# A change to a kernel

A Trainium2 kernel in raw Bass. Each change is traced through the code before it is run; then its result is given, and at the end why.

## The inputs

From the reference program:

~~~python
D_MODEL = 1024
BATCH = 1
SEQ = 256
DEPTH = 1
EPS = 1e-6
ROPE_THETA = 10000.0
Q_BLOCK = 128
A_HEADS = 8
A_HEAD_DIM = 64
A_WIDTH = A_HEADS * A_HEAD_DIM
MOBA_BLOCK = 256
MOBA_TOPK = 3
B_HEADS = 8
B_NOPE = 64
B_ROPE = 32
B_QK = B_NOPE + B_ROPE
B_V = 64
B_Q_RANK = 384
B_KV_RANK = 256
B_WIDTH = B_HEADS * B_V
D_FF = 4 * D_MODEL
IN_SPLITS = (A_WIDTH, A_WIDTH, A_WIDTH, B_Q_RANK, B_KV_RANK, B_ROPE, D_MODEL, D_MODEL)
IN_WIDTH = sum(IN_SPLITS)
kernel_name = "hybrid_gated_moba_mla_block"
_drawn_inputs = setup_inputs
def setup_inputs(seed: int = 0) -> dict:
    key = jax.random.key(seed)
    ks = jax.random.split(key, 15)
    def dense(k, fan_in, shape):
        return jax.random.normal(k, shape, jnp.float32) * fan_in ** -0.5
    def gain(k, shape):
        return 1.0 + 0.02 * jax.random.normal(k, shape, jnp.float32)
    return {
        "x": jax.random.normal(ks[0], (BATCH, SEQ, D_MODEL), jnp.float32),
        "g_mix": gain(ks[1], (DEPTH, D_MODEL)),
        "w_in": dense(ks[2], D_MODEL, (DEPTH, D_MODEL, IN_WIDTH)),
        "b_gate": 0.02 * jax.random.normal(ks[3], (DEPTH, 2, D_MODEL), jnp.float32),
        "g_cq": gain(ks[4], (DEPTH, B_Q_RANK)),
        "w_q_up": dense(ks[5], B_Q_RANK, (DEPTH, B_Q_RANK, B_HEADS * B_QK)),
        "g_ckv": gain(ks[6], (DEPTH, B_KV_RANK)),
        "w_kv_up": dense(ks[7], B_KV_RANK, (DEPTH, B_KV_RANK, B_HEADS * (B_NOPE + B_V))),
        "w_o_a": dense(ks[8], A_WIDTH, (DEPTH, A_WIDTH, D_MODEL)),
        "w_o_b": dense(ks[9], B_WIDTH, (DEPTH, B_WIDTH, D_MODEL)),
        "w_out": dense(ks[10], D_MODEL, (DEPTH, D_MODEL, D_MODEL)),
        "g_mlp": gain(ks[11], (DEPTH, D_MODEL)),
        "w_ff1": dense(ks[12], D_MODEL, (DEPTH, D_MODEL, D_FF)),
        "w_ff2": dense(ks[13], D_FF, (DEPTH, D_FF, D_MODEL)),
        "g_final": gain(ks[14], (D_MODEL,)),
    }
def setup_inputs(seed=0):
    import zlib
    import numpy as np
    out = dict(_drawn_inputs(seed))
    spreads = {}
    factors = {'g_mix': 8.0, 'b_gate': 8.0, 'g_cq': 8.0, 'g_ckv': 8.0, 'g_mlp': 9.054, 'g_final': 8.278}
    for name, (base, spread) in spreads.items():
        noise = np.random.default_rng([zlib.crc32(name.encode()), seed]).standard_normal(out[name].shape)
        drawn = base * np.exp(spread * noise) if base else spread * noise
        out[name] = jnp.asarray(drawn.astype(out[name].dtype))
    for name, factor in factors.items():
        out[name] = (out[name] * factor).astype(out[name].dtype)
    return out
~~~

## The kernel

This version passes the check below. Parts that the changes do not touch are left out, as marked.

~~~python
from contextlib import ExitStack
import numpy as np
import concourse.bass as bass
from concourse import mybir
F32 = mybir.dt.float32
F32R = mybir.dt.float32r
BF16 = mybir.dt.bfloat16
ALU = mybir.AluOpType
ACT = mybir.ActivationFunctionType
AX_X = mybir.AxisListType.X
P = 128
SEQ, D = 256, 1024
TT = SEQ // P
KT = D // P
A_HEADS, A_DIM = 8, 64
A_WIDTH = A_HEADS * A_DIM
B_HEADS, B_NOPE, B_ROPE, B_V = 8, 64, 32, 64
B_QK = B_NOPE + B_ROPE
Q_RANK, KV_RANK = 384, 256
# ... lines 20 to 26 left out
QUART = 256
HALF = 512
COL_QA, COL_KA, COL_VA = 0, A_WIDTH, 2 * A_WIDTH
COL_CQ = 3 * A_WIDTH
# ... lines 31 to 52 stand in the diff
UNITS = U_FF + 4 * FF_CHUNKS
AHEAD = SLOTS - 1
GROUPS = [(path, t, range(h + odd, h + (8 >> t), 2)) for path in range(2) for t in range(TT)
          for h in range(0, 8, 8 >> t) for odd in range(2)]
NG = len(GROUPS)
PAIRS = NG // 2
SCORE_SLOT = (3, 8, 12, 16, 21, 25)
TURN_SLOT = (7, 11, 15, 20, 24, 28)
VALUE_SLOT = (8, 12, 16, 21, 25, 29)
S_BANK = 4
O_GROUP = [max(g for g in range(NG) if GROUPS[g][:2] == (path, t)) for path in range(2) for t in range(TT)]
# ... lines 64 to 69 stand in the diff
REWARM = 4
X_PARTS = ((0, 0, KT), (1, 0, 4), (1, 4, KT))
G_BANK = 1
GLAT_BANK = 7
TURNED = tuple((t, k) for t in range(TT) for k in range(4))
X_BANK = {(0, 0): 4, (0, 1): 5, (0, 2): 2, (0, 3): 3, (1, 0): 4, (1, 1): 5, (1, 2): 3, (1, 3): 3}
X_COL = {(1, 3): P}
BOTH_BANK = {4: 6, 5: 7, 6: 2, 7: 2}
BOTH_READY = {4: 1, 5: 2, 6: 4, 7: 4}
ROW_BANK = (2, 3, 0, 1)
U_BANK = 4
# ... lines 81 to 94 left out
def hybrid_block(nc, x, g_mix, w_in, b_gate, g_cq, w_q_up, g_ckv, w_kv_up, w_o_a, w_o_b, w_out,
# ... lines 96 to 99 left out
    w_q_v = w_q_up[0].rearrange("(k p) n -> p k n", p=P)
    w_kv_v = w_kv_up[0].rearrange("(k p) n -> p k n", p=P)
# ... lines 102 to 104 left out
    with ExitStack() as ctx:
        def sb(name, shape, dt):
            return ctx.enter_context(nc.sbuf_tensor(name, shape, dt))
        def sem(name):
            return ctx.enter_context(nc.semaphore(name))
        raw = sb("raw", [P, SLOTS, SLOT_W], F32)
        whi = sb("whi", [P, SLOTS, SLOT_W], F32R)
        wlo = sb("wlo", [P, SLOTS, SLOT_W], F32R)
        xs = sb("xs", [P, TT, D], F32)
        xT_hi = sb("xT_hi", [P, KT, SEQ], F32R)
        xT_lo = sb("xT_lo", [P, KT, SEQ], F32R)
        lat_hi = sb("lat_hi", [P, 8, SEQ], F32R)
        lat_lo = sb("lat_lo", [P, 8, SEQ], F32R)
# ... lines 118 to 124 stand in the diff
        ident = sb("ident", [P, P], F32)
        ident_h = sb("ident_h", [P, P], BF16)
        causal = sb("causal", [P, P], BF16)
        warm = sb("warm", [P, P], BF16)
        grow = sb("grow", [KT, P], F32)
# ... lines 130 to 134 left out
        rstd = sb("rstd", [P, RSTD_COLS], F32)
# ... lines 136 to 138 left out
        with ExitStack() as mixer:
            gates = mixer.enter_context(nc.sbuf_tensor("gates", [P, TT, 2 * D], F32))
            v_a = mixer.enter_context(nc.sbuf_tensor("v_a", [P, TT, A_WIDTH], F32))
            v_b = mixer.enter_context(nc.sbuf_tensor("v_b", [P, TT, B_HEADS * B_V], F32))
            qkT_a = mixer.enter_context(nc.sbuf_tensor("qkT_a", [P, 2, 4, SEQ], F32))
# ... lines 144 to 147 left out
        ps = ctx.enter_context(nc.psum_tensor("ps", [P, 8, HALF], F32))
        N_MIX, N_CQ, N_CKV, N_MLP, N_FIN = 0, 2, 4, 6, 8
        R_QA, R_QB = 10, 12
        SSQ_MLP, SSQ_FIN = 6, 10
        cq_rows = gates[:, 1, 0:TT * Q_RANK].rearrange("p (t n) -> p t n", t=TT)
# ... lines 153 to 158 stand in the diff
        t24_hi, t24_lo = ([t[:, p, HALF:3 * HALF] for p in range(2)] for t in (t_hi, t_lo))
        left_hi_of = [lat_hi[:, 4 - 4 * p:8 - 4 * p, :].rearrange("p a b -> p (a b)") for p in range(2)]
        left_lo_of = [lat_lo[:, 4 - 4 * p:8 - 4 * p, :].rearrange("p a b -> p (a b)") for p in range(2)]
        left_raw = [rows[:, 2 * p:2 * p + 2, :].rearrange("p a b -> p (a b)") for p in range(2)]
# ... lines 163 to 179 left out
        raw_landed = [sem(f"raw_landed{s}") for s in range(SLOTS)]
# ... lines 181 to 183 left out
        whi_ready = sem("whi_ready")
        wlo_ready = sem("wlo_ready")
# ... lines 186 to 190 left out
        chunk_done = sem("chunk_done")
        act_read = sem("act_read")
        ssq_done = sem("ssq_done")
# ... lines 194 to 205 stand in the diff
        qk_turned = sem("qk_turned")
        qkT_ready = sem("qkT_ready")
        scored = sem("scored")
# ... lines 209 to 264 left out
        fin_rstd = sem("fin_rstd")
        gfin_ready = sem("gfin_ready")
        fin_part = sem("fin_part")
# ... lines 268 to 277 stand in the diff
                first, n, _ = UNITS_OF[c]
                if first <= u < first + n:
# ... lines 280 to 285 stand in the diff
                return mix_done, 3 + (u - U_OUT) // 2
            return (u_done, 2) if u < U_FF + 2 else (w2_used, u - U_FF - 1)
        def bcast(ap, n):
            return ap.unsqueeze(1).broadcast_to([P, n, ap.shape[-1]])
        def unit_source(u):
            for c in range(CHUNKS):
# ... lines 292 to 304 stand in the diff
            n, k = divmod(u - U_OUT, 2)
            return w_out_v[:, 4 * k:4 * k + 4, n * HALF:(n + 1) * HALF]
        def unit_width(u):
            if u >= U_FF:
# ... lines 309 to 314 stand in the diff
            def load_unit(u):
                s, src = u % SLOTS, unit_source(u)
                dst = raw[:, s, 0:unit_width(u)].rearrange("p (k n) -> p k n", k=src.shape[1])
                if u >= SLOTS:
                    sp.wait_ge(wlo_ready, 2 * (u - SLOTS) + 2)
                sp.dma_start(dst, src).then_inc(raw_landed[s], 16)
            def load_first(u, k0, k1, landed):
                src = unit_source(u)
                dst = raw[:, u, 0:unit_width(u)].rearrange("p (k n) -> p k n", k=src.shape[1])
                sp.dma_start(dst[:, k0:k1, :], src[:, k0:k1, :]).then_inc(landed, 16)
            def load_x(i):
                t, cols = X_PARTS[i][0], slice(X_PARTS[i][1] * P, X_PARTS[i][2] * P)
                sp.dma_start(xs[:, t, cols], x_v[:, t, cols]).then_inc(x_landed[i], 16)
            def ff_slot(j):
                return raw[:, (U_FF + j) % SLOTS, :]
            def load_w1(c, p):
                if c == 1:
                    sp.wait_ge(wlo_ready, 2 * (U_FF + p) + 2)
                else:
                    sp.wait_ge(w1_lo, 2 * (2 * (c - 2) + p) + 2)
                cols = c * HALF + p * 256
# ... lines 336 to 380 left out
            for n in range(2):
                cols = slice(HALF + n * QUART, HALF + (n + 1) * QUART)
# ... lines 383 to 387 left out
        def _(pool):
# ... lines 389 to 402 left out
            pool.dma_start(tab_b[:, :, :, :], rope_b).then_inc(tab_landed, 16)
            n_var = [0]
            n_rstd = [0]
            def inverse_root(src, dst, w, width, rest=EPS):
# ... lines 407 to 410 left out
                pool.tensor_tensor(rstd[:, dst:dst + w], var[:, dst:dst + w], neg_half[:, 0:w],
                                   ALU.pow).then_inc(rstd_done, 1)
                n_rstd[0] += 1
                pool.wait_ge(rstd_done, n_rstd[0])
            def scaled(src, dst, factor):
# ... lines 416 to 429 stand in the diff
                pool.dma_start(gates[:, t, :], b_row.partition_broadcast(P)).then_inc(bias_landed, 16)
            pool.wait_ge(scored, NG // 2)
            pool.dma_start(g_mlp_row, g_mlp[0].partition_broadcast(P)).then_inc(grow_landed, 16)
            pool.dma_start(g_fin_row, g_final.partition_broadcast(P)).then_inc(grow_landed, 16)
            def sum_blocks(c, p):
                s = (U_FF + 2 + p) % SLOTS
                rows_of = w_ff2[0, c * HALF + p * 256:c * HALF + (p + 1) * 256, :].rearrange("(f p) n -> p f n", p=P)
                pool.wait_ge(raw_landed[s], 16 * ((U_FF + 2 + p) // SLOTS + 1 + c))
# ... lines 438 to 442 left out
            for t in range(TT):
                first = ssq[:, SSQ_MLP + 2 * t:SSQ_MLP + 2 * t + 1]
                pool.wait_ge(ssq_done, 6 + 2 * t + 1)
                pool.tensor_scalar(var[:, 10:11], first, 1.0 / D, EPS, ALU.mult, ALU.add).then_inc(var_done, 1)
# ... lines 447 to 460 left out
            pool.tensor_tensor(final_rows[:, 1, 0:HALF], xs[:, 1, 0:HALF], g_fin_row[:, 0:HALF],
                               ALU.mult).then_inc(fin_scaled, 1)
# ... lines 463 to 469 left out
        RSTD_MIX, RSTD_QA, RSTD_CQ, RSTD_QB, RSTD_CKV, RSTD_MLP, RSTD_FIN = 1, 2, 3, 4, 5, 6, 8
        @block.scalar
        def _(act):
            def copy(dst, src, scale=1.0):
                return nc.scalar.activation(dst, src, ACT.Copy, scale=scale)
            def high(u, h):
                s, w = u % SLOTS, unit_width(u) // 2
                if h == 0:
# ... lines 478 to 483 stand in the diff
                high(u, 1)
            def squares(src, n, col, junk):
                nc.scalar.activation(junk, src, ACT.Square, accum_out=ssq[:, col:col + 1]).then_inc(ssq_done, 1)
            def chunk(c, t):
                act.wait_ge(chunk_done, TT * c + t + 1)
# ... lines 489 to 529 stand in the diff
            act.wait_ge(gains_turned, 1)
            copy(gcol[:, 0:KT], ps[:, G_BANK, 0:KT]).then_inc(gcol_ready, 1)
            act.wait_ge(gcol_ready, 1)
            def x_high(t, k):
                act.wait_ge(x_turned, TURNED.index((t, 3 if t and k == 2 else k)) + 1)
                col = X_COL.get((t, k), 0)
# ... lines 536 to 541 left out
            def first_high(k):
                w = slice(k * Q_RANK, (k + 1) * Q_RANK)
                act.wait_ge((k_landed + [raw_landed[0]])[k], 16)
                copy(whi[:, 0, w], raw[:, 0, w]).then_inc(k_high[1] if k == 1 else whi_ready, 1)
# ... lines 546 to 577 left out
            for t in range(TT):
                copy(ckv_rows[:, t, :], chunk(CKV, t)[:, 0:KV_RANK],
                     rstd[:, N_MIX + t:N_MIX + t + 1]).then_inc(lat_rows, 1)
            act.wait_ge(lat_rows, 4)
# ... lines 582 to 585 left out
            copy(gcol[:, KT:KT + 5], ps[:, GLAT_BANK, 0:5]).then_inc(gcol_ready, 1)
            act.wait_ge(gcol_ready, 2)
            for k in range(5):
                if k % 2 == 0:
                    act.wait_ge(latT, k // 2 + 1)
                copy(lat_hi[:, k, :], ps[:, 4 + k // 2, (k % 2) * SEQ:(k % 2 + 1) * SEQ],
                     gcol[:, KT + k:KT + k + 1]).then_inc(latT_hi, 1)
            high_unit(8)
            high_unit(9)
            high_unit(10)
# ... lines 596 to 605 stand in the diff
            qkT_copy(3)
# ... lines 607 to 622 stand in the diff
                act.wait_ge(max_ready, g + 1)
                if g >= 2:
                    act.wait_ge(p_turned, g - 1)
                for i, h in enumerate(heads):
                    cols = slice(i * keys, (i + 1) * keys)
# ... lines 628 to 637 left out
            def oT_high(j):
                path, t = divmod(j, 2)
                act.wait_ge(pv_done, O_GROUP[j] + 1)
                copy(oT_hi[:, path, :, t * P:(t + 1) * P],
                     ps[:, O_BANK, :].rearrange("p (b s) -> p b s", b=4)).then_inc(oT_hi_done, 1)
            def pT_copy(g):
                act.wait_ge(p_turned, g + 1)
# ... lines 645 to 657 stand in the diff
                exps(2 * pair)
                exps(2 * pair + 1)
                high(U_GATE + AHEAD + 1 + pair, 0)
# ... lines 661 to 669 left out
            def turned_high(j, done, ready, t, half, scale=1.0):
                act.wait_ge(done, j + 1)
# ... lines 672 to 787 left out
            def final_act(t, n):
# ... lines 789 to 793 left out
                cols = slice(n * HALF, (n + 1) * HALF)
# ... lines 795 to 813 left out
        @block.vector
        def _(dve):
# ... lines 816 to 821 stand in the diff
            def low_unit(u):
                low(u, 0)
                low(u, 1)
            def chunk(c, t):
# ... lines 826 to 832 stand in the diff
                shape = dict(h=heads)
                a = tmp_a.rearrange("p (h n) -> p h n", **shape)
                b = tmp_b.rearrange("p (h n) -> p h n", **shape)
                cos, sin = bcast(tab[:, 0, t, :], heads), bcast(tab[:, 1, t, :], heads)
                nc.vector.scalar_tensor_tensor(out=a, in0=src, scalar=r, in1=cos, op0=ALU.mult, op1=ALU.mult)
                nc.vector.scalar_tensor_tensor(out=b[:, :, 0:half], in0=src[:, :, half:dim], scalar=r,
                                               in1=sin[:, :, 0:half], op0=ALU.mult, op1=ALU.mult)
                nc.vector.scalar_tensor_tensor(out=b[:, :, half:dim], in0=src[:, :, 0:half], scalar=r,
                                               in1=sin[:, :, half:dim], op0=ALU.mult,
# ... lines 842 to 847 stand in the diff
                    src = chunk(c, t).rearrange("p (h n) -> p h n", h=A_HEADS)
                    col = (N_MIX if c == KA else R_QA) + t
                    slot = 2 * (c - KA) + t
# ... lines 851 to 864 stand in the diff
                nc.vector.scalar_tensor_tensor(out=xT_lo[:, k, rows_of], in0=src, scalar=gcol[:, k:k + 1],
                                               in1=xT_hi[:, k, rows_of].bitcast(F32),
                                               op0=ALU.mult, op1=ALU.subtract).then_inc(xT_lo_done, 1)
            def x_low(t, k):
                col = X_COL.get((t, k), 0)
# ... lines 870 to 874 left out
            def first_low(k):
                w = slice(k * Q_RANK, (k + 1) * Q_RANK)
                dve.wait_ge(*(k_high[k], 1) if k < 2 else (whi_ready, k - 1))
                nc.vector.tensor_tensor(wlo[:, 0, w], raw[:, 0, w], whi[:, 0, w].bitcast(F32),
                                        ALU.subtract).then_inc(k_low if k < 2 else wlo_ready, 1)
            dve.wait_ge(k_landed[0], 16)
            nc.vector.tensor_copy(whi[:, 0, 0:Q_RANK], raw[:, 0, 0:Q_RANK]).then_inc(k_high[0], 1)
# ... lines 882 to 889 left out
            for k in range(4, KT):
                x_low_both(k)
                w = slice((k - 4) * Q_RANK, (k - 3) * Q_RANK)
                dve.wait_ge(*(even_high, k // 2 - 1) if k % 2 == 0 else (whi_ready, k // 2 + 1))
                nc.vector.tensor_tensor(wlo[:, 1, w], raw[:, 1, w], whi[:, 1, w].bitcast(F32),
                                        ALU.subtract).then_inc(even_low if k % 2 == 0 else wlo_ready, 1)
            for u in range(2, 7):
                low_unit(u)
            dve.wait_ge(tab_landed, 32)
            dve.wait_ge(rstd_done, RSTD_MIX)
# ... lines 900 to 907 stand in the diff
                dve.wait_ge(latT_hi, min(k // 2 * 2 + 2, 5))
                nc.vector.scalar_tensor_tensor(out=lat_lo[:, k, :],
                                               in0=ps[:, 4 + k // 2, (k % 2) * SEQ:(k % 2 + 1) * SEQ],
                                               scalar=gcol[:, KT + k:KT + k + 1],
                                               in1=lat_hi[:, k, :].bitcast(F32),
                                               op0=ALU.mult, op1=ALU.subtract).then_inc(latT_lo, 1)
            low_unit(8)
            rotate_a(KA)
            low_unit(9)
            low_unit(10)
            dve.wait_ge(rstd_done, RSTD_QA)
            rotate_a(QA)
# ... lines 920 to 931 stand in the diff
                keys, n = P * (t + 1), len(heads)
                src = ps[:, S_BANK + g % 2, :].rearrange("p (h k) -> p h k", h=n)
                diag = src[:, :, t * P:keys]
                dve.wait_ge(scored, g // 2 + 1)
                nc.vector.tensor_tensor(diag, diag, bcast(causal[:, :], n), ALU.add).then_inc(masked, 1)
                dve.wait_ge(masked, g + 1)
                nc.vector.tensor_reduce(negmax[:, g, 0:n], src, AX_X, ALU.max, negate=True).then_inc(max_ready, 1)
            def p_scale(g):
                path, t, heads = GROUPS[g]
                keys, n = P * (t + 1), len(heads)
# ... lines 942 to 944 left out
                nc.vector.reciprocal(r, rowsum[:, 2 * path + t, of]).then_inc(rrow_ready, 1)
                dve.wait_ge(rrow_ready, g + 1)
                p = prob[:, g % 2, :].rearrange("p (h k) -> p h k", h=n)
                nc.vector.tensor_tensor(p, p, r.unsqueeze(2).broadcast_to([P, n, keys]),
                                        ALU.mult).then_inc(p_scaled, 1)
            def oT_low(j):
                path, t = divmod(j, 2)
# ... lines 952 to 1021 left out
            def h_norm(t):
# ... lines 1023 to 1026 left out
                for n in range(2):
                    cols = slice(n * HALF, (n + 1) * HALF)
# ... lines 1029 to 1196 left out
            def gain(n):
                cols = slice(n * HALF, (n + 1) * HALF)
# ... lines 1199 to 1221 left out
            for n in range(2):
                cols = slice(HALF + n * QUART, HALF + (n + 1) * QUART)
# ... lines 1224 to 1227 left out
        def _(pe):
            def product(dst, a_hi, a_lo, b_hi, b_lo, start, stop):
                nc.tensor.matmul(dst, a_hi, b_hi, start=start, stop=False)
                nc.tensor.matmul(dst, a_hi, b_lo, start=False, stop=False)
                return nc.tensor.matmul(dst, a_lo, b_hi, start=False, stop=stop)
            def turn(bank, srcs, width, done):
                for b, src in enumerate(srcs):
                    m = nc.tensor.transpose(ps[0:width, bank, b * P:(b + 1) * P], src, ident[:, :])
                m.then_inc(done, 1)
            def blocks(ap, w=P):
                return [ap[:, b * w:(b + 1) * w] for b in range(4)]
            def proj(c, k, row_blocks=range(TT)):
# ... lines 1240 to 1242 left out
                if u == 0:
                    pe.wait_ge(k_low if k < 2 else wlo_ready, k % 2 + 1)
                elif u == 1:
                    pe.wait_ge(*(even_low, k // 2 - 1) if k % 2 == 0 else (wlo_ready, k // 2 + 1))
                elif k % kts == 0:
                    pe.wait_ge(wlo_ready, 2 * u + (1 if kts % 2 == 0 else 2))
                elif kts % 2 == 0 and k % kts == kts // 2:
                    pe.wait_ge(wlo_ready, 2 * u + 2)
                if k == 0 and c - 2 in ACT_READ:
# ... lines 1252 to 1262 stand in the diff
                    if k == kn - 1:
                        m.then_inc(chunk_done, 1)
                if k % kts == kts - 1 and k < kn - 1 and TT - 1 in row_blocks:
                    m.then_inc(chunk_half, 1)
            def proj_all(c, start=0, end=None):
# ... lines 1268 to 1289 stand in the diff
                turn(5, [tiles[k][:, t, :] for k in (2, 3) for t in range(TT)], P, latT)
                turn(6, [tiles[k][:, t, :] for k in (4,) for t in range(TT)], P, latT)
            pe.wait_ge(warm_ready, 1)
            def keep_busy(n, bank=0):
                for _ in range(n):
                    nc.tensor.matmul(ps[:, bank, 0:P], warm[:, :], warm[:, :], start=True, stop=True)
            keep_busy(WARM_UP[0])
            def turn_x(t, k):
                if k < 4:
                    bank, col = X_BANK[t, k], X_COL.get((t, k), 0)
                else:
                    bank, col = BOTH_BANK[k], k % 2 * SEQ + t * P
# ... lines 1302 to 1317 left out
            def highs(k):
                dst, a_hi, _, b_hi, _ = first_part(k)
# ... lines 1320 to 1322 left out
            def x_lows(k):
                dst, _, a_lo, b_hi, _ = first_part(k)
                pe.wait_ge(xT_lo_done, TURNED.index((0, k)) + 1)
                nc.tensor.matmul(dst, a_lo, b_hi, start=False, stop=False)
            def w_lows(k):
                dst, a_hi, _, _, b_lo = first_part(k)
# ... lines 1329 to 1362 left out
            nc.tensor.transpose(ps[:, GLAT_BANK, 0:5], grow_lat[:, :], ident[0:5, 0:5]).then_inc(gains_turned, 1)
            turn_latents()
            proj_all(KA, 6)
            proj_all(QA, 0, 6)
            pe.wait_ge(latT_lo, 2)
            turn_qk(0)
            turn_qk(1)
# ... lines 1370 to 1376 stand in the diff
            pe.wait_ge(latT_lo, 5)
# ... lines 1378 to 1414 stand in the diff
            def values(pair):
                path, t, _ = GROUPS[2 * pair]
# ... lines 1417 to 1424 stand in the diff
                for i in range(len(GROUPS[2 * pair][2])):
                    for kb in range(t + 1):
                        for g in (2 * pair, 2 * pair + 1):
                            h, b = GROUPS[g][2][i], i * (t + 1) + kb
                            m = nc.tensor.matmul(ps[h % 2 * 64:h % 2 * 64 + 64, O_BANK, h // 2 * P:(h // 2 + 1) * P],
                                                 v[:, kb, h * 64:(h + 1) * 64],
                                                 prob[:, 2 + g % 2, b * P:(b + 1) * P],
# ... lines 1432 to 1440 stand in the diff
                    values(VALUE_SLOT.index(slot))
                if slot in TURN_SLOT:
                    g = 2 * TURN_SLOT.index(slot)
# ... lines 1444 to 1446 left out
            def mixer_out(i):
                t, n = divmod(i, 2)
                for path in range(2):
                    u = U_WO + 2 * n + path
                    if t == 0:
                        pe.wait_ge(wlo_ready, 2 * u + 2)
                    if path == 0:
                        if i == 0:
                            pe.wait_ge(oT_lo_done, 4)
                            pe.wait_ge(gate_lin, TT * (NGATE - 1))
                        elif i == 1:
                            pe.wait_ge(gate_lin, TT * NGATE)
# ... lines 1459 to 1522 left out
            def mlp_out_last(t, p, n):
# ... lines 1524 to 1526 left out
                for part in range(1 + halves):
                    for f in range(2):
                        w = slice(f * D + n * HALF, f * D + (n + 1) * HALF)
                        bank, cols = ROW_BANK[2 * t + n], slice(0, HALF)
                        if halves:
                            w = slice(w.start + part * QUART, w.start + (part + 1) * QUART)
                            bank, cols = (bank, U_BANK)[part], slice(0, QUART)
# ... lines 1534 to 1641 left out
~~~

## The check

Each version is built for the chip and then run in the instruction-level simulator with its race detector on. The run must end, and the outputs must be finite and agree with the reference within bounds. A version can fail by a data race, a semaphore race, a deadlock, NaN or inf, wrong values, a read of memory that it has not written, or a refusal by the build. The simulator fills memory that was never written with NaN and refuses most reads of bytes that still belong to an earlier tile.

## Change 1, to the kernel above

~~~diff
--- before.py
+++ after.py
@@ -31,22 +31,18 @@
 COL_CKV = COL_CQ + Q_RANK
 CKV_W = KV_RANK + B_ROPE
 COL_GATE = COL_CKV + CKV_W
-CQ, CKV, KA, QA, VA, QB0, QB1, KVB0, KVB1, GATE0 = range(10)
+CQ, CKV, KA, QA, VA, GATE0 = range(6)
 NGATE = 2 * D // HALF
 CHUNKS = GATE0 + NGATE
-SHAPE = {CQ: (Q_RANK, KT), CKV: (CKV_W, KT), KA: (HALF, KT), QA: (HALF, KT), VA: (HALF, KT),
-         QB0: (4 * B_QK, 3), QB1: (4 * B_QK, 3), KVB0: (HALF, 2), KVB1: (HALF, 2)}
+SHAPE = {CQ: (Q_RANK, KT), CKV: (CKV_W, KT), KA: (HALF, KT), QA: (HALF, KT), VA: (HALF, KT)}
 SHAPE.update({GATE0 + n: (HALF, KT) for n in range(NGATE)})
 SLOTS = 4
 SLOT_W = 2048
-UNITS_OF = {}
-_u = 0
-for _c in range(CHUNKS):
-    _n = 2 if SHAPE[_c][1] == KT else 1
-    UNITS_OF[_c] = (_u, _n, SHAPE[_c][1] // _n)
-    _u += _n
-U_GATE = UNITS_OF[GATE0][0]
-U_WO = _u
+U_QB = 2 * GATE0
+U_KVB = U_QB + 2
+U_GATE = U_KVB + 2
+UNITS_OF = {_c: (2 * _c if _c < GATE0 else U_GATE + 2 * (_c - GATE0), 2, KT // 2) for _c in range(CHUNKS)}
+U_WO = U_GATE + 2 * NGATE
 U_OUT = U_WO + 4
 U_FF = U_OUT + 4
 FF_CHUNKS = D_FF // HALF
@@ -64,6 +60,12 @@
 T_BANK = (6, 4)
 O_BANK = 7
 QK_BANK = (7, 4, 5, 6)
+QN_BANK = (2, 3)
+QR_BANK = (0, 1)
+KN_BANK = (4, 7)
+VB_BANK = (0, 1)
+QR_TURNED = 6
+OWN = 4 * B_NOPE
 Y_BANK = (2, 0, 2, 0)
 RSTD_COLS = 24
 WARM_UP = (22, 7)
@@ -118,7 +120,7 @@
         qkT_b = sb("qkT_b", [P, 2, 8, SEQ], F32)
         rows = sb("rows", [P, 4, HALF], F32)
         prob = sb("prob", [P, 4, HALF], F32)
-        k_rope = sb("k_rope", [P, TT, B_ROPE], F32)
+        k_rope = sb("k_rope", [P, TT, 4 * B_ROPE], F32)
         k_tmp = sb("k_tmp", [P, 2, B_ROPE], F32)
         tab_a = sb("tab_a", [P, 2, TT, A_DIM], F32)
         tab_b = sb("tab_b", [P, 2, TT, B_ROPE], F32)
@@ -153,6 +155,7 @@
         ckv_rows = gates[:, 1, TT * Q_RANK:TT * (Q_RANK + KV_RANK)].rearrange("p (t n) -> p t n", t=TT)
         g_mlp_row = qkT_b[:, 1, 0:4, :].rearrange("p a b -> p (a b)")
         g_fin_row = qkT_b[:, 1, 4:8, :].rearrange("p a b -> p (a b)")
+        qn_T, qr_T, kr_T, kn_T = qkT_b[:, 0, 0:4, :], qkT_b[:, 0, 4:6, :], qkT_b[:, 0, 6, :], qkT_b[:, 1, 0:4, :]
         oT_hi = lat_hi[:, :, :].rearrange("p (path k) s -> p path k s", path=2)
         oT_lo = lat_lo[:, :, :].rearrange("p (path k) s -> p path k s", path=2)
         t3_hi, t3_lo = ([t[:, p, 0:HALF] for p in range(2)] for t in (t_hi, t_lo))
@@ -194,12 +197,21 @@
         var_done = sem("var_done")
         rstd_done = sem("rstd_done")
         lat_rows = sem("lat_rows")
+        lat_normed = sem("lat_normed")
         latT = sem("latT")
         latT_hi = sem("latT_hi")
         latT_lo = sem("latT_lo")
         rope_part = sem("rope_part")
         rows_dve = sem("rows_dve")
-        rows_act = sem("rows_act")
+        qn_done = sem("qn_done")
+        qn_ready = sem("qn_ready")
+        qr_done = sem("qr_done")
+        qr_turned = sem("qr_turned")
+        qr_ready = sem("qr_ready")
+        kn_done = sem("kn_done")
+        kn_ready = sem("kn_ready")
+        vb_done = sem("vb_done")
+        vb_ready = sem("vb_ready")
         krope_done = sem("krope_done")
         krope_turned = sem("krope_turned")
         krope_spread = sem("krope_spread")
@@ -268,10 +280,8 @@
         fin_rows = sem("fin_rows")
         fin_rows_act = sem("fin_rows_act")
         out_stored_act = sem("out_stored_act")
-        ACT_READ = {CQ: (lat_rows, 2), CKV: (lat_rows, 4), VA: (act_read, 2), QB0: (rows_act, 2),
-                    QB1: (rows_act, 4), KVB0: (rows_act, 6), KVB1: (rows_act, 8)}
-        DVE_READ = {CKV: (krope_done, 2), KA: (rows_dve, 2), QA: (rows_dve, 4), QB0: (rows_dve, 6),
-                    QB1: (rows_dve, 8)}
+        ACT_READ = {CQ: (lat_rows, 2), CKV: (lat_rows, 4), QA: (qn_ready, 2), VA: (vb_ready, 2)}
+        DVE_READ = {CKV: (krope_done, 2), KA: (rows_dve, 2)}
         DVE_READ.update({GATE0 + q: (gate_lin, TT * (q + 1)) for q in range(NGATE)})
         def used(u):
             for c in range(CHUNKS):
@@ -280,6 +290,8 @@
                     if u < first + n - 1:
                         return chunk_half, 1 + sum(UNITS_OF[b][1] == 2 for b in range(c))
                     return chunk_done, TT * (c + 1)
+            if u < U_GATE:
+                return (qr_done, TT) if u < U_KVB else (vb_done, TT)
             if u < U_OUT:
                 return y_done, 4 + u - U_WO + 1
             if u < U_FF:
@@ -292,13 +304,13 @@
                 first, n, kts = UNITS_OF[c]
                 if first <= u < first + n:
                     k0, w = (u - first) * kts, SHAPE[c][0]
-                    if c in (QB0, QB1):
-                        return w_q_v[:, :, (c - QB0) * w:(c - QB0 + 1) * w]
-                    if c in (KVB0, KVB1):
-                        return w_kv_v[:, :, (c - KVB0) * w:(c - KVB0 + 1) * w]
                     col = {CQ: COL_CQ, CKV: COL_CKV, KA: COL_KA, QA: COL_QA, VA: COL_VA}.get(
                         c, COL_GATE + (c - GATE0) * HALF)
                     return w_in_v[:, k0:k0 + kts, col:col + w]
+            if u < U_KVB:
+                return w_q_v[:, :, (u - U_QB) * 4 * B_QK:(u - U_QB + 1) * 4 * B_QK]
+            if u < U_GATE:
+                return w_kv_v[:, :, (u - U_KVB) * HALF:(u - U_KVB + 1) * HALF]
             if u < U_OUT:
                 n, path = divmod(u - U_WO, 2)
                 return w_o_v[path][:, :, n * HALF:(n + 1) * HALF]
@@ -309,6 +321,15 @@
                 return SLOT_W
             s = unit_source(u).shape
             return s[1] * s[2]
+        def up_part(u, h):
+            k_tiles, n = (3, B_QK) if u < U_KVB else (2, B_NOPE + B_V)
+            cols = slice(0, B_NOPE) if h == 0 else slice(B_NOPE, n)
+            width = 4 * (cols.stop - cols.start)
+            start = h * k_tiles * OWN
+            src = raw[:, u % SLOTS, 0:k_tiles * 4 * n].rearrange("p (k h n) -> p k h n", k=k_tiles, h=4)[:, :, :, cols]
+            dst = [w[:, u % SLOTS, start:start + k_tiles * width].rearrange("p (k h n) -> p k h n", k=k_tiles, h=4)
+                   for w in (whi, wlo)]
+            return src, dst[0], dst[1]
         block = ctx.enter_context(nc.Block())
         @block.sync
         def _(sp):
@@ -416,14 +437,21 @@
                 pool.tensor_scalar(rstd[:, dst:dst + TT], rstd[:, src:src + TT], factor, None,
                                    ALU.mult).then_inc(rstd_done, 1)
                 n_rstd[0] += 1
+            def normed(rows_of, col):
+                pool.wait_ge(rstd_done, n_rstd[0])
+                for t in range(TT):
+                    pool.tensor_scalar(rows_of[:, t, :], rows_of[:, t, :], rstd[:, col + t:col + t + 1], None,
+                                       ALU.mult).then_inc(lat_normed, 1)
             pool.wait_ge(ssq_done, 2)
             inverse_root(ssq[:, N_MIX:N_MIX + TT], N_MIX, TT, D)
             scaled(N_MIX, R_QA, SCALE_A)
             pool.wait_ge(ssq_done, 4)
             inverse_root(ssq[:, N_CQ:N_CQ + TT], N_CQ, TT, Q_RANK)
             scaled(N_CQ, R_QB, SCALE_B)
+            normed(cq_rows, R_QB)
             pool.wait_ge(ssq_done, 6)
             inverse_root(ssq[:, N_CKV:N_CKV + TT], N_CKV, TT, KV_RANK)
+            normed(ckv_rows, N_CKV)
             pool.wait_ge(latT, 3)
             b_row = b_gate[0].rearrange("a d -> (a d)")
             for t in range(TT):
@@ -478,6 +506,10 @@
                     act.wait_ge(raw_landed[s], 16 * (u // SLOTS + 1))
                     if u >= SLOTS:
                         act.wait_ge(*used(u - SLOTS))
+                if U_QB <= u < U_GATE:
+                    src, hi, _ = up_part(u, h)
+                    copy(hi, src).then_inc(whi_ready, 1)
+                    return
                 copy(whi[:, s, h * w:(h + 1) * w], raw[:, s, h * w:(h + 1) * w]).then_inc(whi_ready, 1)
             def high_unit(u):
                 high(u, 0)
@@ -489,41 +521,23 @@
                 return ps[:, 2 * (c % 2) + t, 0:SHAPE[c][0]]
             def qkT_copy(e):
                 act.wait_ge(qk_turned, e + 1)
-                bank = QK_BANK[e % 4]
-                src = ps[:, bank, :].rearrange("p (b s) -> p b s", b=4)
-                if e < 4:
-                    which, t = 1 - e // 2, e % 2
-                    copy(qkT_a[:, which, :, t * P:(t + 1) * P], src).then_inc(qkT_ready, 1)
-                elif e < 8:
-                    c, t = (e - 4) // 2, e % 2
-                    copy(qkT_b[0:B_QK, 0, 4 * c:4 * c + 4, t * P:(t + 1) * P],
-                         src[0:B_QK, :, :]).then_inc(qkT_ready, 1)
-                else:
-                    c, t = (e - 8) // 2, e % 2
-                    for odd in range(2):
-                        m = copy(qkT_b[0:B_NOPE, 1, 4 * c + odd:4 * c + 4:2, t * P:(t + 1) * P],
-                                 src[odd * B_NOPE:(odd + 1) * B_NOPE, 0:2, :])
-                    m.then_inc(qkT_ready, 1)
-            def up_rows(c, t):
-                src = chunk(c, t).rearrange("p (h n) -> p h n", h=4)
-                slot = 2 * ((c - QB0) % 2) + t
-                dst = rows[:, slot, 0:4 * B_QK].rearrange("p (h n) -> p h n", h=4)[:, :, 0:B_NOPE]
-                if c >= KVB0:
-                    dst = rows[:, slot, 0:4 * B_NOPE].rearrange("p (h n) -> p h n", h=4)
-                    act.wait_ge(qk_turned, 4 + 2 * (c - KVB0) + t + 1)
-                    act.wait_ge(rstd_done, RSTD_CKV)
-                    r = rstd[:, N_CKV + t:N_CKV + t + 1]
-                    h = 4 * (c - KVB0)
-                    copy(v_b[:, t, h * B_V:(h + 4) * B_V].rearrange("p (h n) -> p h n", h=4),
-                         src[:, :, B_NOPE:B_NOPE + B_V], r)
-                else:
-                    act.wait_ge(qk_turned, 2 * (c - QB0) + t + 1)
-                    act.wait_ge(rstd_done, RSTD_QB)
-                    r = rstd[:, R_QB + t:R_QB + t + 1]
-                copy(dst, src[:, :, 0:B_NOPE], r).then_inc(rows_act, 1)
-            def up_both(c):
-                up_rows(c, 0)
-                up_rows(c, 1)
+                which, t = 1 - e // 2, e % 2
+                copy(qkT_a[:, which, :, t * P:(t + 1) * P],
+                     ps[:, QK_BANK[e], :].rearrange("p (b s) -> p b s", b=4)).then_inc(qkT_ready, 1)
+            def q_own(i):
+                act.wait_ge(qn_done, i + 1)
+                copy(qn_T[:, 2 * i:2 * i + 2, :],
+                     ps[:, QN_BANK[i], :].rearrange("p (b s) -> p b s", b=2)).then_inc(qn_ready, 1)
+            def k_own(i):
+                act.wait_ge(kn_done, i + 1)
+                copy(kn_T[:, 2 * i:2 * i + 2, :],
+                     ps[:, KN_BANK[i], :].rearrange("p (b s) -> p b s", b=2)).then_inc(kn_ready, 1)
+            def q_rotated():
+                act.wait_ge(qr_turned, 1)
+                copy(qr_T, ps[:, QR_TURNED, :].rearrange("p (b s) -> p b s", b=2)).then_inc(qr_ready, 1)
+            def v_rows(t):
+                act.wait_ge(vb_done, t + 1)
+                copy(v_b[:, t, :], ps[:, VB_BANK[t], :]).then_inc(vb_ready, 1)
             act.dma_start(grow[:, :], g_mix[0].rearrange("(k p) -> k p", p=P)).then_inc(gmix_landed, 16)
             act.wait_ge(zeroed, 4)
             nc.scalar.activation(rrow[:, 0, 0:TT], neg_half[:, :], ACT.Exp)
@@ -596,10 +610,7 @@
             qkT_copy(0)
             qkT_copy(1)
             act.wait_ge(krope_turned, 1)
-            for t in range(TT):
-                copy(qkT_b[B_NOPE:B_QK, 1, :, t * P:(t + 1) * P],
-                     ps[0:B_ROPE, QK_BANK[2], t * P:(t + 1) * P]
-                     .unsqueeze(1).broadcast_to([B_ROPE, B_HEADS, P])).then_inc(krope_spread, 1)
+            copy(kr_T, ps[:, QK_BANK[2], 0:SEQ]).then_inc(krope_spread, 1)
             high_unit(11)
             high_unit(12)
             qkT_copy(2)
@@ -607,16 +618,13 @@
             for t in range(TT):
                 copy(v_a[:, t, :], chunk(VA, t), rstd[:, N_MIX + t:N_MIX + t + 1]).then_inc(act_read, 1)
             high_unit(13)
-            up_both(QB0)
+            q_own(0)
+            q_own(1)
             high_unit(14)
-            up_both(QB1)
             high_unit(15)
-            qkT_copy(4)
-            qkT_copy(5)
-            up_both(KVB0)
+            k_own(0)
+            k_own(1)
             high_unit(16)
-            qkT_copy(6)
-            qkT_copy(7)
             def exps(g):
                 path, t, heads = GROUPS[g]
                 keys = P * (t + 1)
@@ -645,13 +653,10 @@
                 if g >= 2:
                     act.wait_ge(pv_done, g - 1)
                 copy(prob[:, 2 + g % 2, :], ps[:, T_BANK[g % 2], :]).then_inc(pT_ready, 1)
-            up_both(KVB1)
-            qkT_copy(8)
-            qkT_copy(9)
-            qkT_copy(10)
-            high(U_GATE + AHEAD, 0)
-            qkT_copy(11)
-            high(U_GATE + AHEAD, 1)
+            v_rows(0)
+            v_rows(1)
+            high_unit(U_GATE + AHEAD)
+            q_rotated()
             for pair in range(PAIRS):
                 if 2 * pair - 1 in O_GROUP:
                     oT_high(O_GROUP.index(2 * pair - 1))
@@ -816,6 +821,10 @@
             def low(u, h):
                 s, w = u % SLOTS, unit_width(u) // 2
                 dve.wait_ge(whi_ready, 2 * u + h + 1)
+                if U_QB <= u < U_GATE:
+                    src, hi, lo = up_part(u, h)
+                    nc.vector.tensor_tensor(lo, src, hi.bitcast(F32), ALU.subtract).then_inc(wlo_ready, 1)
+                    return
                 nc.vector.tensor_tensor(wlo[:, s, h * w:(h + 1) * w], raw[:, s, h * w:(h + 1) * w],
                                         whi[:, s, h * w:(h + 1) * w].bitcast(F32),
                                         ALU.subtract).then_inc(wlo_ready, 1)
@@ -826,7 +835,7 @@
                 dve.wait_ge(chunk_done, TT * c + t + 1)
                 return ps[:, 2 * (c % 2) + t, 0:SHAPE[c][0]]
             n_rot = [0]
-            def rotate(src, dst, tab, t, r, heads, dim, tmp_a, tmp_b, done, before):
+            def rotate(src, dst, tab, t, r, heads, dim, tmp_a, tmp_b, done, before, copies=1):
                 if before:
                     dve.wait_ge(done, before)
                 half = dim // 2
@@ -842,6 +851,8 @@
                                                op1=ALU.mult).then_inc(rope_part, 1)
                 n_rot[0] += 1
                 dve.wait_ge(rope_part, n_rot[0])
+                if copies > 1:
+                    a, b = bcast(tmp_a, copies), bcast(tmp_b, copies)
                 nc.vector.tensor_tensor(dst, a, b, ALU.add).then_inc(done, 1)
             def rotate_a(c):
                 for t in range(TT):
@@ -851,14 +862,12 @@
                     rotate(src, rows[:, slot, :].rearrange("p (h n) -> p h n", h=A_HEADS), tab_a, t,
                            rstd[:, col:col + 1], A_HEADS, A_DIM, prob[:, 0, :],
                            prob[:, 1, :], rows_dve, slot)
-            def rotate_qb(c):
-                for t in range(TT):
-                    src = chunk(c, t).rearrange("p (h n) -> p h n", h=4)[:, :, B_NOPE:B_QK]
-                    slot = 2 * (c - QB0) + t
-                    dve.wait_ge(rows_act, slot + 1)
-                    dst = rows[:, slot, 0:4 * B_QK].rearrange("p (h n) -> p h n", h=4)[:, :, B_NOPE:B_QK]
-                    rotate(src, dst, tab_b, t, rstd[:, R_QB + t:R_QB + t + 1], 4, B_ROPE,
-                           prob[:, 0, 0:4 * B_ROPE], prob[:, 1, 0:4 * B_ROPE], rows_dve, 4 + slot)
+            def rotate_q(t):
+                dve.wait_ge(qr_done, t + 1)
+                dve.wait_ge(qk_turned, t + 1)
+                rotate(ps[:, QR_BANK[t], 0:QUART].rearrange("p (h n) -> p h n", h=B_HEADS),
+                       rows[:, t, 0:QUART].rearrange("p (h n) -> p h n", h=B_HEADS), tab_b, t, 1.0, B_HEADS, B_ROPE,
+                       prob[:, 0, 0:QUART], prob[:, 1, 0:QUART], rows_dve, 2 * TT + t)
             nc.vector.memset(warm[:, :], 0.0).then_inc(warm_ready, 1)
             def split_low(k, rows_of, src, hi_done):
                 dve.wait_ge(xT_hi_done, hi_done)
@@ -900,8 +909,8 @@
             for t in range(TT):
                 dve.wait_ge(lat_rows, 3 + t)
                 rotate(chunk(CKV, t)[:, KV_RANK:CKV_W].rearrange("p (h n) -> p h n", h=1),
-                       k_rope[:, t:t + 1, :], tab_b, t, rstd[:, N_MIX + t:N_MIX + t + 1], 1, B_ROPE,
-                       k_tmp[:, 0, :], k_tmp[:, 1, :], krope_done, t)
+                       k_rope[:, t, :].rearrange("p (c n) -> p c n", c=4), tab_b, t,
+                       rstd[:, N_MIX + t:N_MIX + t + 1], 1, B_ROPE, k_tmp[:, 0, :], k_tmp[:, 1, :], krope_done, t, 4)
             low_unit(7)
             dve.wait_ge(gcol_ready, 2)
             for k in range(5):
@@ -920,12 +929,10 @@
             low_unit(11)
             low_unit(12)
             low_unit(13)
-            dve.wait_ge(rstd_done, RSTD_QB)
-            rotate_qb(QB0)
+            rotate_q(0)
+            rotate_q(1)
             low_unit(14)
-            rotate_qb(QB1)
             low_unit(15)
-            dve.wait_ge(krope_done, 2)
             low_unit(16)
             def row_max(g):
                 path, t, heads = GROUPS[g]
@@ -1252,11 +1259,9 @@
                     pe.wait_ge(*ACT_READ[c - 2])
                 if k == 0 and c - 2 in DVE_READ:
                     pe.wait_ge(*DVE_READ[c - 2])
-                up = QB0 <= c <= KVB1
-                a_hi, a_lo, k0 = (lat_hi, lat_lo, 0 if c < KVB0 else 3) if up else (xT_hi, xT_lo, 0)
                 for t in row_blocks:
                     m = product(ps[:, 2 * (c % 2) + t, 0:w],
-                                a_hi[:, k0 + k, t * P:(t + 1) * P], a_lo[:, k0 + k, t * P:(t + 1) * P],
+                                xT_hi[:, k, t * P:(t + 1) * P], xT_lo[:, k, t * P:(t + 1) * P],
                                 whi[:, u % SLOTS, k % kts * w:(k % kts + 1) * w],
                                 wlo[:, u % SLOTS, k % kts * w:(k % kts + 1) * w],
                                 k == 0, k == kn - 1)
@@ -1268,22 +1273,45 @@
                 for k in range(start, SHAPE[c][1] if end is None else end):
                     proj(c, k)
             def turn_qk(e):
-                slot = e % 4
                 if e == 2:
-                    pe.wait_ge(krope_spread, TT)
-                if e < 8:
-                    pe.wait_ge(rows_dve, e + 1)
-                if e >= 4:
-                    pe.wait_ge(rows_act, e - 4 + 1)
-                    pe.wait_ge(qkT_ready, e - 3)
-                if e >= 8:
-                    turn(QK_BANK[e % 4], blocks(rows[:, slot, :])[0:2], P, qk_turned)
-                elif e >= 4:
-                    turn(QK_BANK[e % 4], blocks(rows[:, slot, 0:4 * B_QK], B_QK), B_QK, qk_turned)
-                else:
-                    turn(QK_BANK[e % 4], blocks(rows[:, slot, :]), P, qk_turned)
+                    pe.wait_ge(krope_spread, 1)
+                pe.wait_ge(rows_dve, e + 1)
+                turn(QK_BANK[e], blocks(rows[:, e, :]), P, qk_turned)
+            def own_parts(u, k_tiles, k0, bank, done):
+                pe.wait_ge(wlo_ready, 2 * u + 1)
+                for b in range(2):
+                    for k in range(k_tiles):
+                        w = slice(k * OWN + b * P, k * OWN + (b + 1) * P)
+                        m = product(ps[:, bank, b * SEQ:(b + 1) * SEQ], whi[:, u % SLOTS, w], wlo[:, u % SLOTS, w],
+                                    lat_hi[:, k0 + k, :], lat_lo[:, k0 + k, :], k == 0, k == k_tiles - 1)
+                m.then_inc(done, 1)
+            def last_parts(u, k_tiles, n, k0, banks, done):
+                pe.wait_ge(wlo_ready, 2 * u + 4)
+                s = u % SLOTS
+                for t in range(TT):
+                    for k in range(k_tiles):
+                        a = (slice(None), k0 + k, slice(t * P, (t + 1) * P))
+                        w = slice(k_tiles * OWN + k * n, k_tiles * OWN + (k + 1) * n)
+                        m = product(ps[:, banks[t], 0:2 * n].rearrange("p (u n) -> p u n", u=2), lat_hi[a], lat_lo[a],
+                                    whi[:, s:s + 2, w], wlo[:, s:s + 2, w], k == 0, k == k_tiles - 1)
+                    m.then_inc(done, 1)
+            def up_queries():
+                pe.wait_ge(rows_dve, 2 * TT)
+                for i in range(2):
+                    own_parts(U_QB + i, 3, 0, QN_BANK[i], qn_done)
+                pe.wait_ge(act_read, TT)
+                last_parts(U_QB, 3, 4 * B_ROPE, 0, QR_BANK, qr_done)
+            def up_keys():
+                pe.wait_ge(qkT_ready, 2)
+                for i in range(2):
+                    own_parts(U_KVB + i, 2, 3, KN_BANK[i], kn_done)
+                pe.wait_ge(rows_dve, 3 * TT)
+                last_parts(U_KVB, 2, 4 * B_V, 3, VB_BANK, vb_done)
+            def turn_rotated():
+                pe.wait_ge(qkT_ready, 4)
+                turn(QR_TURNED, [rows[:, t, b * P:(b + 1) * P] for b in range(2) for t in range(TT)], P, qr_turned)
             def turn_latents():
-                pe.wait_ge(lat_rows, 4)
+                pe.wait_ge(lat_normed, 4)
                 tiles = [cq_rows[:, :, k * P:(k + 1) * P] for k in range(3)] + \
                         [ckv_rows[:, :, k * P:(k + 1) * P] for k in range(2)]
                 turn(4, [tiles[k][:, t, :] for k in (0, 1) for t in range(TT)], P, latT)
@@ -1370,7 +1398,8 @@
             pe.wait_ge(latT_lo, 4)
             pe.wait_ge(krope_done, 2)
             for t in range(TT):
-                m = nc.tensor.transpose(ps[0:B_ROPE, QK_BANK[2], t * P:(t + 1) * P], k_rope[:, t, :], ident[:, :])
+                m = nc.tensor.transpose(ps[:, QK_BANK[2], t * P:(t + 1) * P],
+                                        k_rope[:, t, :], ident[:, :])
             m.then_inc(krope_turned, 1)
             proj_all(QA, 6)
             proj_all(VA, 0, 6)
@@ -1378,37 +1407,38 @@
             turn_qk(2)
             turn_qk(3)
             proj_all(VA, 6)
-            proj_all(QB0)
-            proj_all(QB1)
-            turn_qk(4)
-            turn_qk(5)
-            proj_all(KVB0)
-            turn_qk(6)
-            turn_qk(7)
-            proj_all(KVB1)
+            up_queries()
+            up_keys()
             def scores(pair):
                 path, t, _ = GROUPS[2 * pair]
                 keys = P * (t + 1)
                 heads = [h for both in zip(GROUPS[2 * pair][2], GROUPS[2 * pair + 1][2]) for h in both]
                 if pair == 0:
-                    pe.wait_ge(qkT_ready, 11)
+                    pe.wait_ge(qkT_ready, 4)
+                    pe.wait_ge(kn_ready, 1)
                 else:
                     pe.wait_ge(pT_ready, 2 * pair)
                 if pair == NG // 4:
-                    pe.wait_ge(qkT_ready, 12)
-                for i, h in enumerate(heads):
-                    dst = ps[:, S_BANK + i % 2, i // 2 * keys:(i // 2 + 1) * keys]
-                    if path == 0:
-                        b = h % 2 * A_DIM
-                        q, k = (qkT_a[b:b + A_DIM, w, h // 2, :] for w in range(2))
-                    else:
-                        q, k = (qkT_b[0:B_QK, w, h, :] for w in range(2))
-                    m = nc.tensor.matmul(dst, q[:, t * P:(t + 1) * P], k[:, 0:keys], start=True, stop=True)
+                    pe.wait_ge(qn_ready, 2)
+                    pe.wait_ge(kn_ready, 2)
+                    pe.wait_ge(qr_ready, 1)
+                for i in range(0, len(heads), 2):
+                    cols, rows_of = slice(i // 2 * keys, (i // 2 + 1) * keys), slice(t * P, (t + 1) * P)
+                    for h in heads[i:i + 2]:
+                        b = slice(h % 2 * A_DIM, h % 2 * A_DIM + A_DIM)
+                        q, k = (qkT_a[b, w, h // 2, :] for w in range(2)) if path == 0 else \
+                            (w[b, h // 2, :] for w in (qn_T, kn_T))
+                        m = nc.tensor.matmul(ps[:, S_BANK + h % 2, cols], q[:, rows_of], k[:, 0:keys], start=True,
+                                             stop=(path == 0))
+                    for h in heads[i:i + 2] if path == 1 else ():
+                        b = slice(h % 4 * B_ROPE, (h % 4 + 1) * B_ROPE)
+                        m = nc.tensor.matmul(ps[:, S_BANK + h % 2, cols], qr_T[b, h // 4, rows_of], kr_T[b, 0:keys],
+                                             start=False, stop=True)
                 m.then_inc(scored, 1)
             def turn_p(g):
                 pe.wait_ge(p_scaled, g + 1)
                 if g == 0:
-                    pe.wait_ge(qkT_ready, 12)
+                    pe.wait_ge(qr_ready, 1)
                 elif g % 2 == 0:
                     pe.wait_ge(pT_ready, g - 1)
                 turn(T_BANK[g % 2], blocks(prob[:, g % 2, :]), P, p_turned)
@@ -1417,8 +1447,9 @@
                 pe.wait_ge(pT_ready, 2 * pair + 2)
                 if pair == 0:
                     pe.wait_ge(act_read, 2)
+                    pe.wait_ge(kn_ready, 2)
                 if pair == PAIRS // 2:
-                    pe.wait_ge(rows_act, 8)
+                    pe.wait_ge(vb_ready, 2)
                 if 2 * pair - 1 in O_GROUP:
                     pe.wait_ge(oT_lo_done, O_GROUP.index(2 * pair - 1) + 1)
                 v = (v_a, v_b)[path]
@@ -1432,9 +1463,8 @@
                                                  start=(kb == 0), stop=(kb == t))
                 m.then_inc(pv_done, 2)
             for slot in range(NGATE * KT):
-                if slot in (1, 2):
-                    turn_qk(6 + 2 * slot)
-                    turn_qk(7 + 2 * slot)
+                if slot == SCORE_SLOT[0]:
+                    turn_rotated()
                 if slot in SCORE_SLOT:
                     scores(SCORE_SLOT.index(slot))
                 if slot in VALUE_SLOT:
~~~

### Trace

1. Hunks in order.
 - Constants: QB0..KVB1 leave the chunk list, GATE0 becomes 5, and U_QB, U_KVB and U_GATE are computed.
 - New banks: QN (2,3), QR (0,1), KN (4,7), VB (0,1), QR_TURNED 6.
 - `k_rope` widens to 128 columns per row block. `qn_T, qr_T, kr_T, kn_T` become views of `qkT_b`.
 - `rows_act` is replaced by qn, qr, kn, vb and `lat_normed` semaphores. ACT_READ, DVE_READ, `used` and `unit_source` are re-keyed.
 - `up_part` splits the weights of units 10 to 13. Pool gains `normed`.
 - ACT gets `q_own`, `k_own`, `q_rotated`, `v_rows`. DVE gets `rotate_q` and `copies`.
 - PE gets `own_parts`, `last_parts`, `turn_rotated`, new score matmuls and changed waits.

2. Unit numbers. U_QB = 2*5 = 10, U_KVB = 12, U_GATE = 14, U_WO = 22. The old table gave five chunks of two units (0 to 9), four single units (10 to 13), then 14, so they agree. GATE0 was 9 and is 5, both odd, so `2 * (c % 2) + t` still starts at bank 2. `chunk_half` counts two-unit chunks, and all chunks now have two.

3. Layout in `up_part`. Q unit: raw is 3*384 = 1152 elements, viewed (k, h, 96). Part 0 goes to k*256 + h*64, and part 1 starts at 768 with 128 per k, ending at 1152. KV: part 0 is 2*256 = 512, and part 1 starts at 512, ending at 1024. `own_parts` reads `k * OWN + b * P`, two heads of 64. `last_parts` reads `k_tiles * OWN + k * n` with n = 128 or 256, which matches. `whi[:, s:s + 2, w]`: s = 10 % 4 = 2 gives slots 2,3; s = 12 % 4 = 0 gives slots 0,1. The output is 256 or 512 columns, one bank at most. All four slot bodies are written before use: `2 * u + 1` covers part 0, and `2 * u + 4` covers both parts of both units.

4. Are the slots overwritten early? Unit 14 needs used(10) = (qr_done, 2), which follows both own and last reads of units 10 and 11. Unit 16 needs used(12) = (vb_done, 2). The TensorE page says matmuls complete in program order, so the last increment covers the earlier reads.

5. Normalisation. Pool's `normed(cq_rows, R_QB)` runs after ssq_done 4 and a wait on `n_rstd` = 4, in place; `normed(ckv_rows, N_CKV)` runs after count 5. The RSTD constants 1 to 6 keep their meaning, because `normed` does not touch `rstd_done`. `turn_latents` waits for `lat_normed` 4, which is 2 + 2. The squares lines are left out; the ssq_done counts order them before Pool. Scaling latent rows commutes with the projection, and `rotate_q` passes 1.0, so the factor is applied once.

6. Key rope. `bcast(tmp_a, 4)` gives [P,4,32] into a [P,4,32] view. Its transpose is [128,128] per t, in bank 5 columns 0:256. `latT_lo` 4 frees that bank, and turn_qk(2) waits for `krope_spread` 1 before rewriting it. `kr_T` has a copy at partitions 0, 32, 64 and 96.

7. PSUM in `up_queries`. Banks 2,3 were QA, read by DVE: `rows_dve` 4. Banks 0,1 were VA, read by ACT: `act_read` 2. Each `own_parts` half finishes its k loop before the next start=True in that bank. That start clears bits over the whole bank and leaves data, so the first half survives.

8. `up_keys`. Banks 4 and 7 held qkT copies 1 and 0, and `qkT_ready` 2 covers both. V writes banks 0,1 after `rows_dve` 6, which is `rotate_q`'s last add. Gate chunk 5 (banks 2,3) waits for `(qn_ready, 2)` under QA; gate chunk 6 (banks 0,1) waits for `(vb_ready, 2)` under VA. Chunk 7 waits for gate_lin 2.

9. `rotate_q(t)` overwrites rows[:, t, 0:256]. The reader of that row is turn e = t, covered by `qk_turned` t+1. The temporaries in prob wait for `rows_dve` 4+t. `exps(0)` writes prob only after scores, which PE issues after `rows_dve` 6.

10. Could it hang? ACT: high 13, q_own, high 14 and 15 (qr_done 2), k_own, high 16 (vb_done 2), v_rows, high 17, q_rotated. PE needs wlo 28 for V, so low 13, which DVE issues before `rotate_q`. `rotate_q` needs qr_done, which needs act_read and wlo 24. DVE's low 14 then meets ACT's high 14. q_rotated waits for slot 3, whose preceding gate work needs only unit 14. No cycle appears.

11. `turn_rotated` writes bank 6 after `qkT_ready` 4; order (b, t) gives qr_T[:, b, t*128]. Its rows were covered by the earlier `rows_dve` 6. turn_p(0) reuses bank 6 after `qr_ready` 1. Scores 0 take banks 4 and 5 after `kn_ready` 1 and `qkT_ready` 4. Values 0 take bank 7 after `kn_ready` 2.

12. Score values. For h = 5: qn_T partitions 64:128, index 2; qr_T partitions 32:64, index 1; kr_T partitions 32:64. Both matmuls target bank 5 and the same columns. Between them only bank 4 is started, so accumulation keeps its bits. The last head, h = 7, uses partitions 96:128, a row position that the Trainium skill's TensorE page lists as valid.

13. Do different row tiles meet in one bank? Rope h = 2 uses rows 64:96 into bank 4, and nope h = 4 uses rows 0:64 into bank 4 two matmuls later. No row is shared between them. The Trainium skill's PSUM page says row tiles may not write one bank at the same time, and no semaphore separates these. They sit in one queue with in-order completion, but overlap on silicon is conceivable. The measured collision is within one tiling mode, while these are 64-row and 32-row tiles. This stays open as the main risk; whether the race detector models two writes of one engine is not printed.

14. Overlays. g_mlp_row shares qkT_b[:, 1, 0:4] with `kn_T`, and Pool's load waits for `scored` 6, all pairs. `k_rope` grows 768 bytes per partition; the full total cannot be formed. The ACT and DVE operands in `up_part` have k and h mergeable to one step.

15. Weighing. Values, counts and bank hand-overs close. The riskiest new access is the rope matmul accumulating into a bank that another row tile also writes. Queue order and the even/odd pairing of `heads[i:i + 2]` keep the sums right, with only the row-tile bank rule unclosed. The forecast is a pass, with a PSUM bank conflict as the first alternative.

Verdict before the run: it passes the check (chance of passing: 71 in 100).

### Result

The version failed with a data race.

~~~text
PsumBankConflict: PSUM bank conflict (core 0): PE WRITE(ps) and the earlier PE WRITE(ps) both use PSUM bank 4, partitions 0-31, and nothing orders them: the earlier instruction is PE instruction #568 and engine PE is only synchronized with PE instructions through #559. PSUM collision: two Tensor Engine matmuls from different row tiles (stationary operands at SBUF partitions 0 and 64, tiling mode 32x128) write the same PSUM bank quadrant (partitions 0-127 and 0-127) without ordering. The PE array runs different row tiles of one tiling mode concurrently; on trn2 this is NRT error 1004 (PSUM_COLLISION) at 4 or more fp32 columns per matmul and silently wrong sums at 1-2 columns.
Prior Instruction I-2322 :  PE Matmult out=[dt.float32@ps_set+2048:[[4096, 128], [1, 128]]] in=[dt.float32@qkT_b_set+1536:[[4096, 32], [1, 128]], dt.float32@qkT_b_set+1024:[[4096, 32], [1, 128]]] start_tensor_calc=False stop_tensor_calc=True tile_size=(32, 128) tile_position=(0, 0) 
Current Instruction I-2326 :  PE Matmult out=[dt.float32@ps_set+2176:[[4096, 128], [1, 128]]] in=[dt.float32@qkT_b_set+263680:[[4096, 32], [1, 128]], dt.float32@qkT_b_set+263168:[[4096, 32], [1, 128]]] start_tensor_calc=False stop_tensor_calc=True tile_size=(32, 128) tile_position=(64, 0) 
~~~

## Why change 1 failed

Another version passed the same check. Against the failing version (the hunks that bear on the fault; 4 others are left out):

~~~diff
--- before.py
+++ after.py
@@ -155,7 +155,8 @@
         ckv_rows = gates[:, 1, TT * Q_RANK:TT * (Q_RANK + KV_RANK)].rearrange("p (t n) -> p t n", t=TT)
         g_mlp_row = qkT_b[:, 1, 0:4, :].rearrange("p a b -> p (a b)")
         g_fin_row = qkT_b[:, 1, 4:8, :].rearrange("p a b -> p (a b)")
-        qn_T, qr_T, kr_T, kn_T = qkT_b[:, 0, 0:4, :], qkT_b[:, 0, 4:6, :], qkT_b[:, 0, 6, :], qkT_b[:, 1, 0:4, :]
+        qn_T, kn_T = (qkT_b[:, w, 0:4, :] for w in range(2))
+        qr_T, kr_T = qkT_b[0:2 * B_ROPE, 0, 4:8, :], qkT_b[0:2 * B_ROPE, 1, 4, :]
         oT_hi = lat_hi[:, :, :].rearrange("p (path k) s -> p path k s", path=2)
         oT_lo = lat_lo[:, :, :].rearrange("p (path k) s -> p path k s", path=2)
         t3_hi, t3_lo = ([t[:, p, 0:HALF] for p in range(2)] for t in (t_hi, t_lo))
@@ -534,7 +535,10 @@
                      ps[:, KN_BANK[i], :].rearrange("p (b s) -> p b s", b=2)).then_inc(kn_ready, 1)
             def q_rotated():
                 act.wait_ge(qr_turned, 1)
-                copy(qr_T, ps[:, QR_TURNED, :].rearrange("p (b s) -> p b s", b=2)).then_inc(qr_ready, 1)
+                for odd in range(2):
+                    m = copy(qr_T[:, odd:4:2, :], ps[odd * 2 * B_ROPE:(odd + 1) * 2 * B_ROPE, QR_TURNED, :]
+                             .rearrange("p (b s) -> p b s", b=2))
+                m.then_inc(qr_ready, 1)
             def v_rows(t):
                 act.wait_ge(vb_done, t + 1)
                 copy(v_b[:, t, :], ps[:, VB_BANK[t], :]).then_inc(vb_ready, 1)
@@ -1431,8 +1435,8 @@
                         m = nc.tensor.matmul(ps[:, S_BANK + h % 2, cols], q[:, rows_of], k[:, 0:keys], start=True,
                                              stop=(path == 0))
                     for h in heads[i:i + 2] if path == 1 else ():
-                        b = slice(h % 4 * B_ROPE, (h % 4 + 1) * B_ROPE)
-                        m = nc.tensor.matmul(ps[:, S_BANK + h % 2, cols], qr_T[b, h // 4, rows_of], kr_T[b, 0:keys],
+                        b = slice(h % 2 * B_ROPE, (h % 2 + 1) * B_ROPE)
+                        m = nc.tensor.matmul(ps[:, S_BANK + h % 2, cols], qr_T[b, h // 2, rows_of], kr_T[b, 0:keys],
                                              start=False, stop=True)
                 m.then_inc(scored, 1)
             def turn_p(g):
~~~

In `scores`, path 1, the failing version slices the rope operands with `b = slice(h % 4 * B_ROPE, (h % 4 + 1) * B_ROPE)` but picks the bank with `S_BANK + h % 2`. Heads 0 and 2 therefore share bank 4, from partitions 0 and 64.

The printed operands match t = 0. I-2322 is head 0, writing bank 4 from column 0. I-2326 is head 2, at `(64, 0)`, writing from column 128. Only head 1's rope and the nope matmuls of heads 2 and 3 lie between them, and no PE wait does.

The rule comes from the message and the skill's PSUM page: two row tiles of one tiling mode may not write one bank quadrant unordered. Disjoint columns and in-order completion do not help.

The repair uses `h % 2 * B_ROPE`, with `qr_T` re-laid so `q_rotated` puts both 64-partition halves of the turned bank on partitions 0 to 63 and `h // 2` selects the pair of heads. Rope row tile and bank then both follow parity, so each bank meets one 32-row tile. That cures the reported pair.

Odd heads still mix nope rows from 64 with rope rows from 32 in bank 5. These are different tiling modes, whose chip behaviour the pass does not settle (not run).

A chip could be harmed if the two overlap: each matmul writes 128 columns, above the 4 at which the page measured error 1004.

The trace in hindsight. Step 13 went wrong. It raised the right rule but compared "rope h = 2" with "nope h = 4" and concluded that "these are 64-row and 32-row tiles". The pair rope h = 0 and rope h = 2 was never listed. The printed `h % 4 * B_ROPE` against `S_BANK + h % 2` gives rows 0 and 64 in bank 4, both 32-row tiles, so the page's measured case applied directly.

Step 13 also left the race open on the detector's behaviour, and step 15 credited "queue order and the even/odd pairing" with keeping the sums right. Pairing separates only neighbouring heads. Queue order does not separate row tiles.

Step 12 tested the operands and accumulation of head 5 and that row position 96 is legal, not which heads share a bank. Its "only bank 4 is started" is also inexact: between head 5's two matmuls only head 4's rope matmul runs, with `start=False`, so nothing is started and the conclusion stands. The old code was safe because path 0 tied bank and `h % 2 * A_DIM` to the same parity, and path 1 read `qkT_b[0:B_QK, w, h, :]`, always from partition 0.

The recounted waits, layouts and slot numbers in the other steps hold.

To carry over. When a change slices matmul operands at several start partitions, tabulate start partition and PSUM bank for every matmul, and check that no bank quadrant receives two row tiles of one tiling mode unordered, whatever the columns.
